# A change to a kernel

A Trainium2 kernel in Tile. Each change is traced through the code before it is run; then its result is given, and at the end why.

## The inputs

From the reference program:

~~~python
D_MODEL = 2048
BATCH = 1
SEQ = 256
DEPTH = 1
EPS = 1e-6
D_MIX = 2 * D_MODEL
CONV_WIDTH = 4
LRU_WIDTH = D_MIX // 2
LRU_HEADS = 16
LRU_HEAD_DIM = LRU_WIDTH // LRU_HEADS
LRU_C = 8.0
SSD_WIDTH = D_MIX - LRU_WIDTH
SSD_HEAD_DIM = 64
SSD_HEADS = SSD_WIDTH // SSD_HEAD_DIM
SSD_GROUPS = 4
HEADS_PER_GROUP = SSD_HEADS // SSD_GROUPS
SSD_STATE = 128
SSD_CHUNK = 128
SSD_GN = SSD_GROUPS * SSD_STATE
XBC_WIDTH = SSD_WIDTH + 2 * SSD_GN
O_LRU_GATE = 0
O_LRU_X = O_LRU_GATE + LRU_WIDTH
O_SSD_Z = O_LRU_X + LRU_WIDTH
O_SSD_XBC = O_SSD_Z + SSD_WIDTH
O_SSD_DT = O_SSD_XBC + XBC_WIDTH
IN_WIDTH = O_SSD_DT + SSD_HEADS
PEER_HEADS = 8
PEER_KEYS = 128
PEER_EXPERTS = PEER_KEYS * PEER_KEYS
PEER_TOPK = 16
PEER_QDIM = 256
PEER_HALF = PEER_QDIM // 2
PEER_BLOCK = 128
kernel_name = "hybrid_rglru_ssd_peer_adaln"
~~~

The reference program's inputs, by name, type and shape:

~~~text
x: float32 [1, 256, 2048]
c: float32 [1, 2048]
w_ada: float32 [1, 2048, 12288]
b_ada: float32 [1, 12288]
norm1_g: float32 [1, 2048]
w_in: float32 [1, 2048, 9248]
lru_conv_w: float32 [1, 4, 2048]
lru_conv_b: float32 [1, 2048]
lru_w_a: float32 [1, 16, 128, 128]
lru_b_a: float32 [1, 16, 128]
lru_w_i: float32 [1, 16, 128, 128]
lru_b_i: float32 [1, 16, 128]
lru_lambda: float32 [1, 2048]
ssd_conv_w: float32 [1, 4, 3072]
ssd_conv_b: float32 [1, 3072]
ssd_dt_bias: float32 [1, 32]
ssd_a_log: float32 [1, 32]
ssd_d: float32 [1, 32]
ssd_norm_g: float32 [1, 2048]
w_out: float32 [1, 4096, 2048]
norm2_g: float32 [1, 2048]
peer_w_q: float32 [1, 2048, 2048]
peer_sub_keys: float32 [1, 8, 2, 128, 128]
peer_u: float32 [1, 16384, 2048]
peer_v: float32 [1, 16384, 2048]
final_norm_g: float32 [2048]
~~~

## The kernel

This version passes the check below. Parts that the changes do not touch are left out, as marked.

~~~python
import math
from contextlib import ExitStack
import concourse.bass as bass
import concourse.tile as tile
from concourse import mybir
from concourse._compat import with_exitstack
FT = mybir.dt.float32
FR = mybir.dt.float32r
F16 = mybir.dt.float16
F8 = mybir.dt.float8e4
U32 = mybir.dt.uint32
I32 = mybir.dt.int32
AF = mybir.ActivationFunctionType
OP = mybir.AluOpType
AX = mybir.AxisListType
T = 256
D = 2048
# ... lines 18 to 29 stand in the diff
SX = 80
GD = 3
RL = (4, 8, 12, 17, 18, 19, 20, 24)
ADA_SSD, ADA_LRU, ADA_OUT = 0.65, 1.1, 0.74
N0 = 12
NQ = 4
NG = 8
ETILES = [72]
for _g in range(4):
    ETILES += [64 + _g, 32 + 4 * _g, 68 + _g, 48 + 4 * _g, 33 + 4 * _g, 49 + 4 * _g, 50 + 4 * _g,
               34 + 4 * _g, 51 + 4 * _g, 35 + 4 * _g]
ETILES += [3, 16, 17, 18, 19, 20, 21, 22, 4, 5, 6, 7, 23]
for _g in range(2, 4):
    ETILES += [4 * _g + _i for _i in range(4)] + [16 + 4 * _g + _i for _i in range(4)]
for _n, _p in enumerate((3, 5, 7)):
    ETILES.insert(_p, _n)
KORDER = list(range(16, 32)) + list(range(16))
COLS = {}
_off = 0
for _n, _w in (("c", 16), ("b_ada", 96), ("g1", 16), ("g2", 16), ("lcw", 64), ("lcb", 16),
               ("lba", 16), ("lbi", 16), ("lam", 16), ("scw", 96), ("scb", 24), ("dtb", 1),
               ("alog", 1), ("dsk", 16), ("sng", 16)):
    COLS[_n] = (_off, _w)
    _off += _w
NCOL = _off
@with_exitstack
def hybrid_kernel(ctx, tc, xT, cols, w_ada, w_in, lru_w, w_o1, w_o2, w_q, keys, u_t, v_t, fng, out):
    nc = tc.nc
    pe, act, dve, pool, sp = nc.tensor, nc.scalar, nc.vector, nc.gpsimd, nc.sync
    ctx.enter_context(tc.manual_schedule())
    const = ctx.enter_context(tc.tile_pool(name="const", bufs=1))
    psum = ctx.enter_context(tc.tile_pool(name="psum", bufs=1, space=bass.MemoryType.PSUM))
    wp = ctx.enter_context(tc.tile_pool(name="wp", bufs=1))
    keep = ctx.enter_context(tc.tile_pool(name="keep", bufs=1))
    mixs = ExitStack()
    mix = mixs.enter_context(tc.tile_pool(name="mix", bufs=1))
    def bank(n):
        return psum.tile([128, 512], FT, name=f"b{n}")
    pair = keep.tile([128, 8, 256], FT, name="X01")
    def xbuf(i):
        return pair[:, 4 * i:4 * i + 4] if i < 2 else keep.tile([128, 4, 256], FT, name=f"X{i}")
    def bc(ap, *shape):
        return ap.to_broadcast(list(shape))
    cc = const.tile([128, NCOL], FT, name="cc")
    sp.dma_start(cc, cols)
    def col(name, i=0, n=1):
        o, w = COLS[name]
        return cc[:, o + i:o + i + n]
    ident = const.tile([128, 128], FT, name="ident")
    mask = mix.tile([128, 128], FT, name="mask")
    ones = const.tile([128, 128], FT, name="ones")
    epsc = const.tile([128, 48], FT, name="epsc")[:, 0:1]
    dve.memset(ones, 1.0)
    dve.memset(epsc, EPS)
    pool.affine_select(ident, ones, pattern=[[-1, 128]], compare_op=OP.is_equal, fill=0.0,
                       base=0, channel_multiplier=1)
    pool.affine_select(mask, ones, pattern=[[1, 128]], compare_op=OP.is_ge, fill=0.0,
                       base=0, channel_multiplier=-1)
    items = []
    for q in range(4):
        for n in range(0, N0, 2):
            items.append(w_in[n:n + 2, :, q * 512:(q + 1) * 512].rearrange("e p c -> p e c"))
    for n in range(N0, NE):
        for h in range(2):
            items.append(w_in[n][:, h * 1024:(h + 1) * 1024])
    korder = KORDER
    items.extend(w_o1[n] for n in range(32))
    items.extend(w_o2[d][:, q * 1024:(q + 1) * 1024] for d in range(8) for q in range(4))
    for q in range(4):
        for n in range(0, NQ, 2):
            items.append(w_q[n:n + 2, :, q * 512:(q + 1) * 512].rearrange("e p c -> p e c"))
    for e in range(NQ, 16):
        for h in range(2):
            items.append(w_q[e][:, h * 1024:(h + 1) * 1024])
    n_x = (len(items) + SX) // 4 * 4
    n_r = n_x + 4
    assert len(items) % 2 == 0
    for n in range(J1 // 4):
        for kp in range(8):
            if len(items) < n_r:
                items.append(u_t[4 * n:4 * n + 4, :, kp * 256:(kp + 1) * 256].rearrange("j p c -> p j c"))
            else:
                j, c = 4 * n + 2 * (kp % 2), kp // 2 * 512
                items.append(u_t[j:j + 2, :, c:c + 512].rearrange("j p c -> p j c"))
    n_alt = len(items)
    items.extend(u_t[J1 + jj][:, h * 1024:(h + 1) * 1024] for jj in range(JD) for h in range(2))
    items.extend(v_t[J1 + jj][:, h * 1024:(h + 1) * 1024] for h in range(2) for jj in range(JD))
# ... lines 117 to 119 left out
    def raw_slot(n):
# ... lines 121 to 123 left out
        if q == 2 and len(two8) < 3:
            two8.append(wp.tile([128, 2, 1024], FT, name="raw", tag="hl3"))
# ... lines 126 to 141 left out
    def issue_split():
        n = st["split"]
        if n < len(items) and (n < n_x + 3 or n - 3 < st["use"]):
# ... lines 145 to 153 left out
            los.append((o, r))
# ... lines 155 to 167 left out
    def defer(f, d=0):
        stages[d].append(f)
    def mid():
        fs = stages.pop(0)
        stages.append([])
# ... lines 173 to 195 left out
    def softplus(o, x, t):
# ... lines 197 to 203 left out
        for d in (11, 9, 7, 5, 3, 1):
            ops.append(lambda: dve.tensor_mul(t[2], t[2], t[1]))
            ops.append(lambda d=d: dve.tensor_scalar(t[2], t[2], 2.0 / d, None, op0=OP.add))
        ops.append(lambda: dve.tensor_mul(t[2], t[2], t[0]))
        ops.append(lambda: dve.scalar_tensor_tensor(o, x, 0.0, t[2], op0=OP.max, op1=OP.add))
# ... lines 209 to 347 left out
    def ada_step(slot):
# ... lines 349 to 361 left out
        if k == 15:
# ... lines 363 to 373 left out
            pedue.append((slot + 2, fin))
# ... lines 375 to 383 left out
    def conv(o, ps, w, bcol, after=None):
# ... lines 385 to 595 left out
    def lru_scan(b):
        def s1():
# ... lines 598 to 613 left out
        return [(None, s1, 0), (None, lambda: defer(s4, 1), 0)]
# ... lines 615 to 810 left out
    for d in range(8, 16):
# ... lines 812 to 834 left out
        if d == 8:
            bg.extend(x2_rows(tb, q) for q in range(2) for tb in range(2))
            bg2.extend((None, scaled(k), 0) for k in range(4))
            bg2.append((None, shift, 0))
# ... lines 839 to 926 left out
    pr = ctx.enter_context(tc.tile_pool(name="pr", bufs=1))
    tk = pr.tile([128, 8192], FT, name="tk")
    s1 = ctx.enter_context(tc.tile_pool(name="s1", bufs=1))
# ... lines 930 to 940 left out
    qT = pr.tile([128, 16, 256], FT, name="qT", tag="W0")
    kT = pr.tile([128, 16, 128], FT, name="kT", tag="W1")
# ... lines 943 to 948 left out
    for tb in range(2):
        a = s1.tile([128, 2128 if tb == 0 else 1800], FT, name=f"ts{tb}")
        TK.append(dict(v16=a[:, 0:256].rearrange("p (e k) -> p e k", e=16),
# ... lines 952 to 959 left out
    ohr = s1.tile([128, 2048], FT, name="ohr")
# ... lines 961 to 964 left out
    adga = ohr[:, 0:512]
    ohbs = [pairs(ohr[:, 512 + 8 * JD * i:512 + 8 * JD * (i + 1)].bitcast(F16), 2, JD) for i in range(3)]
    iota = ohr[:, 1664:1680]
    iT = ohr[:, 1680:1808].bitcast(F16)
    jT = ohr[:, 1808:1936].bitcast(F16)
    tcon = ohr[:, 1936:1968].bitcast(F16).rearrange("p (f a b) -> p f a b", f=2, a=2)
# ... lines 971 to 977 left out
    LV = tab[:, 512:512 + 8 * GL].bitcast(U32).rearrange("p (b g m) -> p b g m", b=2, g=4)
    LW = tab[:, 512 + 8 * GL:512 + 16 * GL].bitcast(U32).rearrange("p (b g m) -> p b g m", b=2, g=4)
    vx = pr.tile([128, D], FT, name="vx")
    S0 = pr.tile([128, D], FT, name="S0")
    lsm = pr.tile([128, 112], FT, name="lsm")
# ... lines 983 to 989 left out
    def list_tile():
        x = s1.tile([128, 2128], FT, name="lists", tag="ts0")
        LS["fld"] = x[:, 0:512].bitcast(F16).rearrange("p (f t) -> p f t", f=NF)
        LS["q16"], LS["m16"] = x[:, 512:640].bitcast(F16), x[:, 640:768].bitcast(F16)
        LS["ix"], LS["mx"] = (x[:, a:b].bitcast(F16).rearrange("p (i q) -> p i q", q=2)
                              for a, b in ((768, 896), (896, 896 + GL)))
        o = 896 + 32
        for i in range(2):
            LS["E", i] = pairs(x[:, o:o + 4 * GL].bitcast(F16), GL)
            o += 4 * GL
            LS["mv", i] = pairs(x[:, o:o + 4 * NF * GL].bitcast(F16), NF, GL)
            o += 4 * NF * GL
        assert o <= 2128 and GL <= 32
        LS["eg"] = [pairs(x[:, 928 + 4 * JD * i:928 + 4 * JD * (i + 1)].bitcast(F16), JD) for i in range(2)]
        for k, n in (("ix", 128), ("mx", GL)):
# ... lines 1005 to 1009 left out
    def gbank():
        gbk.append(gbk.pop(0))
# ... lines 1012 to 1050 left out
    def fin_steps():
# ... lines 1052 to 1108 left out
                e = tt[:, 0, s]
                act.activation(jT[:, s], p[:, 128:256], AF.Copy)
                act.activation(iT[:, s], p[:, 0:128], AF.Copy)
                act.activation(e, p[:, 0:128], AF.Copy)
                act.activation(gT[:, s], p[:, 256:384], AF.Copy)
                act.activation(fld[:, 2, s], p[:, 256:384], AF.Copy, scale=GSCALE)
                dve.scalar_tensor_tensor(eV[:, s], p[:, 128:256], 128.0, e, op0=OP.mult, op1=OP.add)
                dve.scalar_tensor_tensor(fld[:, 3, s], p[:, 256:384], GSCALE, fld[:, 2, s],
                                         op0=OP.mult, op1=OP.subtract)
            dve.tensor_scalar(V[0], jT, float(JA), None, op0=OP.is_lt)
            dve.tensor_scalar(V[2], jT, float(J1), None, op0=OP.is_lt)
            dve.tensor_tensor(V[1], V[2], V[0], op=OP.subtract)
            dve.memset(tt[:, 1], 1.0)
            dve.memset(tt[:, 1].rearrange("p (b t) -> p b t", t=32)[:, :, 0:1], 0.0)
        def p_pe():
            for i in range(2):
                P[i] = p = gbank()
                pe.matmul(p[:, 0:256], tri, V[i], start=True, stop=True)
                pe.matmul(p[:, 256:512], oneh, V[i], start=True, stop=True)
        def p_ew():
            for i in range(2):
                p, n, inc = P[i], tt[:, 2 + i], tt[:, 4 + i]
                act.activation(n, p[:, 256:512], AF.Copy)
                dve.tensor_tensor_scan(inc, tt[:, 1], n, 0.0, op0=OP.mult, op1=OP.add)
                dve.tensor_tensor(n, inc, n, op=OP.subtract)
                dve.tensor_tensor(tt[:, 6 + i], p[:, 0:256], n, op=OP.add)
            for f, x in enumerate((iT, jT)):
                v = lambda y: y.rearrange("p (b t) -> p b t", t=32)
                dve.tensor_tensor(v(LS["fld"][:, f]), v(x),
                                  bc(tcon[:, f].rearrange("p a b -> p (a b)")[:, None, :], 128, 8, 32), op=OP.add)
        def p_ew2():
            pa, pb, pos, pu = tt[:, 6], tt[:, 7], tt[:, 8], tt[:, 9].bitcast(U32)
            mu, qu, qf, x = tt[:, 10].bitcast(U32), tt[:, 11].bitcast(U32), tt[:, 12], tt[:, 13]
            dve.tensor_tensor(pos, pa, V[0], op=OP.mult)
            dve.scalar_tensor_tensor(x, pb, 128.0 * GA, V[1], op0=OP.add, op1=OP.mult)
            dve.tensor_tensor(pu, pos, x, op=OP.add)
            dve.tensor_scalar(mu, pu, 7, None, op0=OP.logical_shift_right)
            dve.tensor_scalar(qu, pu, 127, None, op0=OP.bitwise_and)
            dve.tensor_copy(LS["m16"], mu)
            dve.tensor_copy(qf, qu)
            dve.scalar_tensor_tensor(pos, pa, 128.0 * GA, V[0], op0=OP.is_ge, op1=OP.mult)
            dve.scalar_tensor_tensor(x, V[2], -1.0, pos, op0=OP.add, op1=OP.subtract)
            dve.scalar_tensor_tensor(LS["q16"], x, 1000.0, qf, op0=OP.mult, op1=OP.add)
            dve.scalar_tensor_tensor(x, pb, 128.0 * GB, V[1], op0=OP.is_ge, op1=OP.mult)
            dve.tensor_tensor(x, x, pos, op=OP.add)
        def p_ew3():
            dve.tensor_tensor(gT, gT, tt[:, 13], op=OP.mult)
            for i, g in enumerate((GA, GB)):
                dve.tensor_reduce(flag[:, 1 + i:2 + i], tt[:, 4 + i], axis=AX.X, op=OP.max)
                dve.tensor_scalar(flag[:, 3 + i:4 + i], flag[:, 1 + i:2 + i], 128.0 * g, None, op0=OP.is_gt)
            dve.tensor_tensor(flag[:, 0:1].bitcast(U32), flag[:, 3:4], flag[:, 4:5], op=OP.max)
        dec = [[(None, dec_a(tb, u), 1.0) for u in range(4)] + [(None, dec_b(tb), 1.3)] for tb in range(2)]
        return ([(None, soft, 1.8), (None, expo, 0.3)] + dec[0] + [(None, soft2, 1.2)] + dec[1]
                + [(None, None, 1.0), (t_pe, t_ew, 2.0), (None, None, 1.6), (p_pe, p_ew, 1.5), (None, p_ew2, 1.5)]
                + [(None, lambda: [prep() for _ in range(2)], 2.0), (None, None, 2.2)]), [(None, p_ew3, 1.0), (None, first_rows, 0)]
    def q_evac(e, p):
        if e < NQ:
            act.activation(qT[:, e, :], p, AF.Identity, bias=shq[:, e:e + 1])
            dve.tensor_add(qT[:, e, :], qT[:, e, :], pf[e // 2][:, (e % 2) * 256:(e % 2) * 256 + 256])
        else:
            halves(qT[:, e, :], p)
        if e % 4 == 3:
            bg.extend([(None, None, 1.6)] * (e == 3) + sub_steps(e // 4))
        if e == 15:
            f1, f2 = fin_steps()
            bg.extend(f1)
            bg.extend(l_step(0, n) for n in range(5))
            bg.extend(f2)
            bg.extend(l_step(0, n) for n in range(5, 16))
            bg.append((None, lambda: (l_dec(0), ready()), 2.0))
            bg.append((None, None, 1.5))
            bg.extend(l_step(1, n) for n in range(16))
            bg.append((None, lambda: (l_dec(1), sq.update(lists=False)), 2.0))
            bg.extend(g_step(n) for n in range(32))
    gt = {"n": 0, "ld": 0, "fin": 0}
    sq = {"n": 0, "it": 0, "w": 0, "g": 0, "gel": 0, "made": 0, "on": False, "lists": False, "stored": [False] * 2,
          "ready": False, "rows7": 0, "five": False, "last": -9, "all": 0}
    def gate2_load():
        n = gt["ld"]
        gt["ld"] += 1
# ... lines 1189 to 1195 stand in the diff
        q, k = divmod(n, 16)
        if n >= 64 or (k == 0 and gt["fin"] < q - 1):
            return
        while gt["ld"] < n + 6:
# ... lines 1200 to 1206 stand in the diff
        gt["n"] += 1
        if k == 15:
            a = gt["a"]
            P = {}
            def fin():
                gt["fin"] += 1
                P[0] = p = gbank()
                for i in range(4):
                    pe.matmul(p[:, i:i + 1], a[:, i * 128:(i + 1) * 128], ones[:, 0:1], start=True, stop=True)
            def add():
                dve.tensor_add(mod[:, 5, 4 * q:4 * q + 4], P[0][:, :4], col("b_ada", 80 + 4 * q, 4))
            pedue.append((gt["slot"] + 3, lambda: (fin(), defer(add))))
    for e in range(NQ):
        defer(lambda e=e: q_evac(e, pq[e // 2][:, (e % 2) * 256:(e % 2) * 256 + 256]), e // 2)
    for e in range(NQ, 16):
        p = bank((4, 5, 2)[(e - NQ) % 3])
        tile_h2(p, 1.5, first=4 if e == NQ else 0)
        defer(lambda e=e, p=p: q_evac(e, p))
        if e == 14:
            for _ in range(5):
                gate2_load()
    Wt = []
    gpend, gw, lb = [], [], {}
    chunks = [(b, n) for b in range(2) for n in range(16)] + [(None, n) for n in range(32)]
    oq = [0]
    def prep():
        k = oq[0]
        oq[0] += 1
        tb, n = chunks[k]
        a = ohs[:, k % 4]
        s = slice(n * NG, (n + 1) * NG) if tb is None else slice(tb * 128 + n * NG, tb * 128 + (n + 1) * NG)
        def v(x):
            return x[:, s].rearrange("p (t q) -> p t q", q=2)[:, :, None, :]
        if tb is None:
            x, y, e, o, f, ey = iT, jT, LS["eg"][n % 2], ohbs[n % 3], (2, 3), LS["ix"][:, J1:]
        else:
            x, y, e, o, f, ey = LS["q16"], LS["m16"], LS["E", n % 2], LS["mv", n % 2], range(NF), LS["mx"]
        w = e.shape[2]
        dve.tensor_tensor(a, bc(LS["ix"][:, None], 128, NG // 2, 128, 2), bc(v(x), 128, NG // 2, 128, 2),
                          op=OP.is_equal)
        dve.tensor_tensor(e, bc(ey[:, None], 128, NG // 2, w, 2), bc(v(y), 128, NG // 2, w, 2), op=OP.is_equal)
        for i, k in enumerate(f):
            dve.tensor_tensor(o[:, :, i], e, bc(v(LS["fld"][:, k]), 128, NG // 2, w, 2), op=OP.mult)
        gpend.append((a, o))
    def l_step(tb, n):
        def l_pe():
            a, o = gpend.pop(0)
            if n == 0:
                lb[tb] = bank(3)[:, :4 * NF * GL].rearrange("p (b f) -> p b f", b=4)
            for t in range(NG):
                pe.matmul(lb[tb][:, n // 4], a[:, t // 2, :, t % 2],
                          o[:, t // 2, :, :, t % 2].rearrange("p f m -> p (f m)"),
                          start=(n % 4 == 0 and t == 0), stop=(n % 4 == 3 and t == NG - 1), skip_group_check=True)
        def l_ew():
            if n < 14:
                prep()
            elif tb == 0:
                prep()
            elif n == 15:
                for _ in range(3):
                    prep()
# ... lines 1268 to 1274 stand in the diff
        u0, u1, t0, t1 = (r(i) for i in range(4))
        i0, j0, e, x = u0, u1, r(2, False), r(3, False)
        dve.tensor_copy(u0, p[:, :, 0])
        dve.tensor_copy(u1, p[:, :, 1])
        act.activation(LG[:, tb], p[:, :, 2], AF.Copy)
        dve.tensor_scalar(t0, u0, 7, None, op0=OP.logical_shift_right)
        dve.tensor_scalar(i0, u0, 127, None, op0=OP.bitwise_and)
        dve.tensor_scalar(t1, u1, 7, None, op0=OP.logical_shift_right)
        dve.tensor_scalar(j0, u1, 127, None, op0=OP.bitwise_and)
        dve.scalar_tensor_tensor(LC[:, tb], t1, 16.0, t0, op0=OP.mult, op1=OP.add)
        dve.scalar_tensor_tensor(e, j0, 128.0, i0, op0=OP.mult, op1=OP.add)
        dve.tensor_scalar(x, LC[:, tb], 1.0, float(1 << 22), op0=OP.is_lt, op1=OP.mult)
        dve.tensor_tensor(e, e, x, op=OP.add)
        dve.tensor_copy(LV[:, tb], e)
        for i, (a, b, x1, o) in enumerate(((0, GA, EA, 0), (GA, GL, EB, EA))):
            dve.scalar_tensor_tensor(x[:, :, a:b], LC[:, tb, :, a:b], float(x1), e[:, :, a:b], op0=OP.mult, op1=OP.add)
            dve.scalar_tensor_tensor(LW[:, tb, :, a:b], x[:, :, a:b], float((128 * tb - 32) * x1 - o),
                                     bc(cg[:, i, :, None], 128, 4, b - a), op0=OP.add, op1=OP.add)
        dve.tensor_tensor(LG[:, tb], p[:, :, 3], LG[:, tb], op=OP.add)
    def g_step(n):
        def g_pe():
            if not Wt:
                Wt.extend(pr.tile([128, JD // 2, 256], FT, name="Wt", tag=f"W{b}") for b in range(2))
            a, o = gpend.pop(0)
            pv = gbank()[:, :NG * 2 * JD].rearrange("p (t s j) -> p t s j", t=NG, s=2)
            for t in range(NG):
                pe.matmul(pv[:, t].rearrange("p s j -> p (s j)"), a[:, t // 2, :, t % 2],
                          o[:, t // 2, :, :, t % 2].rearrange("p s j -> p (s j)"), start=True, stop=True)
            W = [(Wt[b][:, :, n * NG:(n + 1) * NG].rearrange("p j t -> p t j"),
                  pv[:, :, :, b * JD // 2:(b + 1) * JD // 2]) for b in range(2)]
            for w, p in W:
                act.activation(w, p[:, :, 0], AF.Copy, scale=1.0 / GSCALE)
            gw.append(W)
        def g_ew():
            for w, p in gw.pop(0):
                dve.scalar_tensor_tensor(w, p[:, :, 1], 1.0 / GSCALE, w, op0=OP.mult, op1=OP.add)
            if n < 29:
                prep()
        return g_pe, g_ew, 1.2
    dram = ctx.enter_context(tc.tile_pool(name="ad", bufs=1, space=bass.MemoryType.DRAM))
    ads2 = [dram.tile([T, x], FT, name=f"ad{i}") for i, x in enumerate((EA, EB))]
    g2d = dram.tile([1, D], FT, name="g2d")
    qb = [None]
    def u_quad(n, pay):
        if qb[0] is None and sq["rows7"]:
            x = (2 * n) % 3
            qb[0] = [(x, 3), ((x + 1) % 3, (x + 2) % 3)]
        ps = [bank(x) for x in (qb[0][n % 2] if qb[0] else ((2 * n) % 3, (2 * n + 1) % 3))]
        for kp in range(8):
            w = take().rearrange("p s (j k i) -> p s j k i", j=4, k=2)
            for kk, tb in ((0, 0), (1, 0), (0, 1), (1, 1)):
                    k = 2 * kp + kk
                    o = ps[tb].rearrange("p (j i) -> p j i", j=4)
                    hh, hl_ = (h2[:, k, i, tb * 128:(tb + 1) * 128] for i in range(2))
                    pe.matmul(o, hh, w[:, 0, :, kk], start=(k == 0), stop=False)
                    pe.matmul(o, hl_, w[:, 0, :, kk], start=False, stop=False)
                    pe.matmul(o, hh, w[:, 1, :, kk], start=False, stop=(k == 15))
            if kp == 7:
                t = keep.tile([128, 2, 512], FT, name="X2")
                for tb in range(2):
                    act.activation(t[:, tb], ps[tb], AF.Copy)
                def store():
                    a, j = (ads2[0], n) if 4 * n < JA else (ads2[1], n - JA // 4)
                    act.dma_start(
                        a[:, j * 512:(j + 1) * 512].rearrange("(b p) e -> p b e", b=2), t)
                    if n == JA // 4 - 1:
                        sq["stored"][0] = True
                    elif n == J1 // 4 - 1:
                        sq["seam"] = sq["tk"] + 4
                defer(store)
            issue_split()
            mid()
            bg_pay(pay)
            it = 8 * n + kp
            sq["at"] = it
            pe_due(it)
            gt["slot"] = it
            if it < 48 or it % 2 == 0:
                gate2_tick()
            if sq["five"] and gt["n"] == 64:
                sq["five"] = False
                add_row(vx)
                if sq["ready"]:
                    v_feed(1)
            if sq["ready"] and not sq["on"] and sq["stored"][0] and gt["n"] == 64 and not pedue:
                open_sparse()
            if sq["on"] and not (bg or bg2 or any(stages)) and sq["rows7"] < 9:
                sq["rows7"] += 1
                if sq["rows7"] == 1:
                    add_row(s1.tile([128, D], FT, name="vq5", tag="ohr"))
# ... lines 1365 to 1370 left out
    Wz = pr.tile([128, NW, 4, 32], FT, name="Wz")
    LG = pr.tile([128, 2, 4, GL], FT, name="LG")
    LC = pr.tile([128, 2, 4, GL], FT, name="LC")
    pool.memset(wA, 0.0)
    quads = ([(0, m) for m in range(GA)] + [(1, m) for m in range(GL)] + [(0, m) for m in range(GA, GL)])
    free, buf, wt, rt, mt = [], {}, {}, {}, {}
    def add_row(x):
        pool.memset(x, 0.0)
        free.append(x)
# ... lines 1380 to 1391 left out
    def w_feed(k=99):
        while k and sq["w"] < 4 * min(NQD, sq["n"] + 4):
# ... lines 1394 to 1396 left out
            i = int(m >= GA)
# ... lines 1398 to 1411 left out
            a, z = wA[:, 4 * (q % 8):4 * (q % 8) + 4], Wz[:, q % NW]
            dve.scalar_tensor_tensor(a, a, 1.0 / GSCALE, LG[:, tb, :, m], op0=OP.mult, op1=OP.mult)
            dve.tensor_tensor(z, z, bc(a[:, :, None], 128, 4, 32), op=OP.mult)
        q = sq["gel"]
        if q >= NQD or q > sq["n"] + 1 or sq["w"] < 4 * q + 4 or sq["it"] < wt[q] + (5 if q == 0 else 6):
            return
        sq["gel"] += 1
        wt[q] = sq["it"]
        tb, m = quads[q]
        a, z = wA[:, 4 * (q % 8):4 * (q % 8) + 4], Wz[:, q % NW]
        act.activation(a, a, AF.Gelu_apprx_tanh)
        dve.tensor_tensor(z, bc(iotac[:, None, :], 128, 4, 32), bc(LC[:, tb, :, m, None], 128, 4, 32),
                          op=OP.is_equal)
    def v_quad(q):
        tb, m = quads[q]
        a, b = (0, GA) if tb == 0 and m < GA else (GA, GL) if tb == 0 else (0, GL)
        if m == a:
            for c in range(4):
                sb[c] = bank(4 + c)
        for c in range(4):
            for g in range(4):
                pe.matmul(sb[c][32 * g:32 * g + 32, :], Wz[:, q % NW, g], buf[4 * q + g][:, c * 512:(c + 1) * 512],
                          start=(m == a), stop=(m == b - 1), skip_group_check=True)
        free.extend(buf.pop(4 * q + g) for g in range(4))
        if m == b - 1:
            if b == GA or tb == 1:
                for c in range(4):
                    act.activation((R["t"][:, 1] if tb else S0)[:, c * 512:(c + 1) * 512], sb[c], AF.Copy)
            else:
                for c in range(4):
                    merge(tb, c, sb[c])
    def sparse():
        q = sq["n"]
        if q >= NQD:
            return
        while sq["made"] <= q:
            sq["it"] += 6
            w_feed()
            w_make()
        sq["n"] += 1
        w_feed(1)
        v_quad(q)
        for g in range(4):
            w_feed(1)
            v_feed(1)
    def first_rows():
        for x in range(4):
            add_row(tk[:, x * D:(x + 1) * D])
        add_row(s1.tile([128, D], FT, name="vq4", tag="ts1"))
        sq["five"] = True
    def ready():
        sq["ready"] = True
        v_feed(6)
    def open_sparse():
        gbk[:] = [3]
        a = 8 * NU - sq["at"] - 1
        sq.update(on=True, a=a, all=a + 4 * JD)
        w_feed(4)
    def tick():
        if not sq["on"]:
            return
        sq["it"] += 1
        sq["tk"] = n = sq.get("tk", 0) + 1
        if n == sq.get("seam"):
            sq["stored"][1] = True
        v_feed()
        w_feed((4 if n < sq.get("seam", 999) or n > sq["seam"] + 8 else 2) if n > 8 else 1)
        w_make()
        q, a = sq["n"], sq["a"] + 12
        due = 1 + (2 * GA - 1) * (n - 6) // (a - 6) if n <= a else 2 * GA + (NQD - 2 - 2 * GA) * (n - a) // (sq["all"] - a)
        if (q < due and n >= sq["last"] + 2 and sq["made"] > q and sq["g"] >= 4 * q + 4
                and sq["it"] >= max(rt[q] + 3, mt[q] + 2)):
            sq["last"] = n
            sparse()
    Wl, ob, sb, R = {}, {}, {}, {}
    xt, xw = [], []
    vq = [(h, jj) for h in range(2) for jj in range(JD)]
    vst = {"q": 0}
    def u_slot(jj):
        p = bank(jj % 2)
# ... lines 1492 to 1498 stand in the diff
            def gelu():
                act.activation(t, t, AF.Gelu_apprx_tanh)
                defer(lambda: dve.tensor_tensor(w, w, t, op=OP.mult))
            defer(gelu)
        defer(ev)
    def wsplit():
        n = vst["q"]
        if n < len(vq):
            h, jj = vq[n]
            b, r = divmod(jj, JD // 2)
            if n == 0:
                xw.append(keep.tile([128, 2, 2, 256], FR, name="X2"))
            t = xw[0][:, n % 2]
            split_to(t[:, 0], t[:, 1], Wt[b][:, r, :])
            Wl[h, jj] = t
            vst["q"] += 1
    def v_slot(h, jj):
        if jj == 0:
            for n in range(4):
                ob[n] = bank((n + 2) % 4)
        if (h, jj) not in Wl:
            wsplit()
        wsplit()
        w = Wl[h, jj]
        v = take()
        for tb in range(2):
            s = slice(tb * 128, (tb + 1) * 128)
            for i, k in ((0, 0), (1, 0), (0, 1)):
                for c in range(2):
                    pe.matmul(ob[tb * 2 + c], w[:, i, s], v[:, k, c * 512:(c + 1) * 512],
                              start=(jj == 0 and (i, k) == (0, 0)), stop=(jj == JD - 1 and k == 1))
        if jj == JD - 1:
            for tb in (1, 0):
                for c in range(2):
                    merge(tb, 2 * h + c, ob[tb * 2 + c])
        issue_split()
        mid()
    rf = const.tile([128, 2, 5], FT, name="rf")
    def rows_load(n):
        if n == 0:
            sp.dma_start(R["t"][:, 2], x2d[128:256, :])
        elif n == 1:
            sp.dma_start(R["t"][:, 3], bass.AP(tensor=g2d.tensor, offset=g2d.offset, ap=[[0, 128], [1, D]]))
        elif n == 2:
            sp.dma_start(R["t"][:, 0], x2d[:128, :])
        elif n < 7:
            s = slice((n - 3) * 512, (n - 2) * 512)
            for y, x, g in ((1, R["t"][:, 1], 2), (0, S0, 0)):
                dve.tensor_tensor(x[:, s], x[:, s], R["t"][:, 3, s], op=OP.mult)
                dve.tensor_tensor(R["t"][:, y, s], R["t"][:, g, s], x[:, s], op=OP.add)
        else:
            sp.dma_start(R["t"][:, 2], bass.AP(tensor=fng.tensor, offset=fng.offset, ap=[[0, 128], [1, D]]))
    def merge(tb, c, ps):
        s = slice(c * 512, (c + 1) * 512)
        dve.tensor_tensor(ps, ps, R["t"][:, 3, s], op=OP.mult)
        a = R["t"][:, tb, s]
        dve.tensor_tensor(a, a, ps, op=OP.add)
        R[tb, c] = R.get((tb, c), tb) + 1
        if R[tb, c] == 2:
            act.activation(ps, a, AF.Square, accum_out=rf[:, tb, c:c + 1])
            if c < 2 and tb == 0:
                pool.tensor_tensor(a, a, R["t"][:, 2, s], op=OP.mult)
    def final(tb):
        a, fn, rows = R["t"][:, tb], R["t"][:, 2], out[tb * 128:(tb + 1) * 128, :]
        for c in range(2 * tb):
            s = slice(c * 512, (c + 1) * 512)
            dve.tensor_tensor(a[:, s], a[:, s], fn[:, s], op=OP.mult)
        q = rf[:, tb, 4:5]
        dve.tensor_reduce(q, rf[:, tb, 0:4], axis=AX.X, op=OP.add)
        act.activation(q, q, AF.Sqrt, scale=1.0 / D, bias=epsc)
        dve.reciprocal(q, q)
        for c in (2, 3):
            s = slice(c * 512, (c + 1) * 512)
            dve.scalar_tensor_tensor(a[:, s], a[:, s], q, fn[:, s], op0=OP.mult, op1=OP.mult)
            if c == 2:
                act.activation(a[:, :1024], a[:, :1024], AF.Copy, scale=q)
                sp.dma_start(rows[:, :1024], a[:, :1024])
            sp.dma_start(rows[:, s], a[:, s])
    NU = J1 // 4
    for n in range(NU):
        if n == 1:
            gbk[:] = [6, 7, 4, 5]
        u_quad(n, 1.0)
        if n == NU - 1:
            bg_flush()
# ... lines 1584 to 1590 stand in the diff
        u_slot(jj)
    mid()
    mid()
    mid()
# ... lines 1595 to 1601 stand in the diff
        sp.dma_start(g2, bass.AP(tensor=g2d.tensor, offset=g2d.offset, ap=[[0, 128], [1, D]]))
        for tb in range(2):
            sp.dma_start(rt_[:, tb], x2d[128 * tb:128 * tb + 128, :])
        dve.memset(x, 0.0)
        dve.memset(sl, 0.0)
        for tb in range(2):
            b = [bank(c) for c in range(4)]
            for t in range(128):
                g, m = divmod(t, 32)
                k = 128 * tb + t
                dve.tensor_copy(ef, eV[:, k:k + 1])
                dve.tensor_scalar(oa, ef, float(EA), float(1 << 22), op0=OP.is_ge, op1=OP.mult)
                dve.scalar_tensor_tensor(ew[0], ef, float(k * EA), oa, op0=OP.add, op1=OP.add)
                dve.tensor_scalar(oa, oa, -1.0, float((1 << 22) + k * EB - EA), op0=OP.mult, op1=OP.add)
                dve.tensor_tensor(ew[1], oa, ef, op=OP.add)
                for i in range(2):
                    pool.indirect_dma_start(w, None, adf[i], bass.IndirectOffsetOnAxis(ap=ew[i], axis=0),
                                            bounds_check=T * (EA, EB)[i] - 1, oob_is_err=False)
                pool.indirect_dma_start(x, None, vf, bass.IndirectOffsetOnAxis(ap=eV[:, k:k + 1], axis=0),
                                        bounds_check=E1 - 1, oob_is_err=False)
                act.activation(w, w, AF.Gelu_apprx_tanh)
                dve.tensor_tensor(z[:, 32:33], w, gT[:, k:k + 1], op=OP.mult)
                for c in range(4):
                    pe.matmul(b[c][32 * g:32 * g + 32, :], z[:, 32 - m:64 - m], x[:, c * 512:(c + 1) * 512],
                              start=(m == 0), stop=(m == 31), skip_group_check=True)
            for c in range(4):
                s = slice(c * 512, (c + 1) * 512)
                dve.tensor_tensor(b[c], b[c], g2[:, s], op=OP.mult)
                dve.tensor_tensor(rt_[:, tb, s], rt_[:, tb, s], b[c], op=OP.add)
            sp.dma_start(x2d[128 * tb:128 * tb + 128, :], rt_[:, tb])
    wsplit()
    R["t"] = keep.tile([128, 4, D], FT, name="H")
    rv = nc.values_load(flag[0:1, 0:1].bitcast(U32), min_val=0, max_val=1,
                        skip_runtime_bounds_check_because="the comparison gives 0 or 1")
    tc.mark_branch_hint_location("spill", hint="LikelyTaken", engines=[
        mybir.EngineType.PE, mybir.EngineType.DVE, mybir.EngineType.Activation, mybir.EngineType.Pool, mybir.EngineType.SP])
    with tc.If(rv > 0, label="spill"):
        spill()
    for h in range(2):
        for jj in range(JD):
            v_slot(h, jj)
            if h == 0 and jj in RL:
                rows_load(RL.index(jj))
            tick()
    while sq["n"] < NQD - 1:
        tick()
        sparse()
    mid()
    mid()
    while sq["made"] < NQD:
        sq["it"] += 6
        w_feed()
        w_make()
    final(1)
    sparse()
    final(0)
def _layout(inp):
    import numpy as np
    def a(n):
        return np.asarray(inp[n])
    def colmaj(v):
        v = np.asarray(v)
        return v.reshape(-1, 128).T
    def pad128(v):
        o = np.zeros((128, 1), np.float32)
        o[:v.shape[0], 0] = v
        return o
    C = np.ascontiguousarray
    f = {}
    f["xT"] = C(a("x")[0].T.reshape(16, 128, T).transpose(1, 0, 2))
    b_ada = a("b_ada")[0].reshape(6, D)
    secs = (1, 0, 2, 4, 3, 5)
    conv = lambda w: w.T.reshape(-1, 128, 4).transpose(1, 0, 2).reshape(128, -1)
    parts = {
        "c": colmaj(a("c")[0]),
        "b_ada": np.concatenate([colmaj(b_ada[s]) for s in secs], 1),
        "g1": colmaj(a("norm1_g")[0]), "g2": colmaj(a("norm2_g")[0]),
        "lcw": conv(a("lru_conv_w")[0]), "lcb": colmaj(a("lru_conv_b")[0]),
        "lba": a("lru_b_a")[0].T, "lbi": a("lru_b_i")[0].T, "lam": colmaj(a("lru_lambda")[0]),
        "scw": conv(a("ssd_conv_w")[0]), "scb": colmaj(a("ssd_conv_b")[0]),
# ... lines 1682 to 1716 left out
~~~

## The check

Each version is built for the chip and then run in the instruction-level simulator with its race detector on. The run must end, and the outputs must be finite and agree with the reference within bounds. A version can fail by a data race, a semaphore race, a deadlock, NaN or inf, wrong values, a read of memory that it has not written, or a refusal by the build. The simulator fills memory that was never written with NaN and refuses most reads of bytes that still belong to an earlier tile. Tile gives a tile its slot at its first write; tiles of one tag take their slots in the order in which the code first writes them, while other ready work may be reordered; a deadlock over slots is found when the kernel is built.

## Change 1, to the kernel above

~~~diff
--- before.py
+++ after.py
@@ -18,12 +18,12 @@
 KD = D // 128
 EPS = 1e-6
 NE = 73
-JD = 28
+JD = 32
 J1 = 128 - JD
 E1 = J1 * 128
 GSCALE = 4096.0
 JA = 44
-GA, GB = 12, 15
+GA, GB = 12, 14
 GL = GA + GB
 NQD = 2 * GL
 NF = 4
@@ -1189,7 +1189,7 @@
         if n < 64:
             q, k = divmod(n, 16)
             i = n % 6
-            gt[n] = vx[:, i * 512:(i + 1) * 512] if i < 2 else S0[:, (i - 2) * 512:(i - 1) * 512]
+            gt[n] = vx[:, i * 512:(i + 1) * 512] if i < 4 else S0[:, (i - 4) * 512:(i - 3) * 512]
             sp.dma_start(gt[n], w_ada[k * 128:(k + 1) * 128, 5 * D + q * 512:5 * D + (q + 1) * 512])
     def gate2_tick():
         n = gt["n"]
@@ -1200,7 +1200,7 @@
             gate2_load()
         w = gt.pop(n)
         if k == 0:
-            gt["a"] = pr.tile([128, 512], FT, name="adgx", tag="xt") if q % 2 else adga
+            gt["a"] = S0[:, 1024:1536] if q % 2 else adga
             dve.tensor_scalar(gt["a"], w, cact[:, 0:1], None, op0=OP.mult)
         else:
             dve.scalar_tensor_tensor(gt["a"], w, cact[:, k:k + 1], gt["a"], op0=OP.mult, op1=OP.add)
@@ -1268,7 +1268,7 @@
         return l_pe, l_ew, 1.2
     def l_dec(tb):
         p = lb[tb].rearrange("p b (f m) -> p b f m", f=NF)
-        w = ohr[:, 1184:1184 + 16 * GL]
+        w = ohr[:, 1280:1280 + 16 * GL]
         def r(i, u=True):
             y = w[:, 4 * GL * i:4 * GL * (i + 1)]
             return (y.bitcast(U32) if u else y).rearrange("p (g m) -> p g m", g=4)
@@ -1492,7 +1492,7 @@
         tile_h2(p, after=tick)
         def ev():
             if not xt:
-                xt.append(pr.tile([128, 2, 256], FT, name="xt"))
+                xt.append(s1.tile([128, 2, 256], FT, name="xt", tag="ts0"))
             t = xt[0][:, jj % 2]
             halves(t, p)
             w = Wt[jj // (JD // 2)][:, jj % (JD // 2), :]
@@ -1584,7 +1584,7 @@
             assert gt["n"] == 64 and not pedue and len(gpend) == 0 and sq["rows7"] > 6
             g2p = gbank()[:16, :128]
             pe.transpose(g2p, mod[:, 5], ident)
-            g2r = pr.tile([128, 512], FT, name="g2r", tag="xt")[:16, :128]
+            g2r = s1.tile([128, 512], FT, name="g2r", tag="ts0")[:16, :128]
             act.activation(g2r, g2p, AF.Copy)
             sp.dma_start(g2d.rearrange("o (k p) -> (o k) p", p=128), g2r)
     for jj in range(JD):
@@ -1595,7 +1595,7 @@
     def spill():
         rt_ = R["t"]
         x, g2 = rt_[:, 2], rt_[:, 3]
-        sl = pr.tile([128, 512], FT, name="sl", tag="xt")
+        sl = s1.tile([128, 512], FT, name="sl", tag="ts0")
         z, w = sl[:, 0:64], sl[:, 64:65]
         ew = [sl[:, 65 + i:66 + i].bitcast(U32) for i in range(2)]
         ef, oa = sl[:, 67:68], sl[:, 68:69]
~~~

### Trace

1. The hunks, in order.
 - Constants: `JD` 28→32, `GB` 15→14. J1 becomes 96, GL 26, NQD 52, NU 24.
 - `gate2_load`: four of six staging slots in `vx`, two in `S0[:, 0:1024]`.
 - `gate2_tick`: the odd accumulator moves from `pr` tag `xt` to `S0[:, 1024:1536]`.
 - `l_dec`: scratch `w` moves to `ohr[:, 1280:1280 + 16 * GL]`.
 - `xt`, `g2r`, `sl`: from `pr` tag `xt` to `s1` tag `ts0`.

2. Shapes that follow JD and GL. `pv` takes `NG * 2 * JD` = 8·2·32 = 512 fp32, exactly one 2 KiB bank. `lb` takes 4·4·26 = 416. In `list_tile`, `o` starts at 928 and grows twice by 104 + 416, ending at 1968, so `assert o <= 2128` holds, as does GL ≤ 32. `LS["eg"]` ends at 928 + 2·128 = 1184. J1/4 = 24 and JA/4 = 11 are whole. The u and v items add 24·8 + 4·32, an even number. These close on arithmetic.

3. Space. `Wt` is `[128, JD // 2, 256]` = 4096 floats. Tag W0 already holds `qT` with 4096 floats. Tag W1 held max(2048, 3584) = 3584 floats and now holds 4096, a growth of 2048 bytes. Tag `xt` in `pr`, 512 floats, disappears, which returns 2048 bytes. `ts0` is sized at 2128 floats and the new tiles need 512. `LG` and `LC` shrink. Among the printed allocations the sum does not grow.

4. Gate staging. With `i = n % 6`, n = 0..3 uses `vx` 0:2048; n = 4 uses `S0` 0:512; n = 5 uses `S0` 512:1024; n = 6 returns to `vx` 0:512. In a middle trip, n = 20 has i = 2, `vx` 1024:1536. The last, n = 63, has i = 3, `vx` 1536:2048. None meets `S0` 1024:1536. Could the odd accumulator be overwritten before its matmuls read it? q = 1 and q = 3 share it, and `gt["fin"] < q - 1` holds q = 3 until two `fin` calls have been made, which includes q = 1. The DMA write and its readers are accesses of tiles that Tile orders. `add_row(vx)` waits for `gt["n"] == 64`, and `S0` is otherwise written in `v_quad`, after `open_sparse` has required 64 and no `pedue`. The move closes there.

5. Tag `ts0`. Its tiles are, in order, `ts0` for TK[0], `lists`, then `g2r`, `xt`, `sl`. Could `g2r` wait for ever on `lists`? Its first write comes after `bg_flush()` and behind `len(gpend) == 0`, so every `prep` reading LS has been written by then. `xt` is first written in the `ev` of the first `u_slot`, after the store that reads `g2r`. `sl` is written in `spill()`, after the three `mid()` calls have drained the deferred gelu and multiply. Each predecessor's accessors precede its successor; no cycle appears.

6. `ohr` layout, by columns. `adga` 0:512. `ohbs` starts at 512 with 8·32 = 256 per buffer, so 512:1280 for three. `iota` is 1664:1680, `iT` 1680:1808, `jT` 1808:1936, `tcon` 1936:1968. Before the change `ohbs` ended at 1184 and `w` covered 1184 + 16·27 = 1616, below 1664. Now `w` covers 1280 + 16·26 = 1696. It runs 32 columns past 1664: all of `iota`, and the first 16 floats of `iT`, which are 32 fp16 values, tokens 0 to 31.

7. Are those columns truly written? `r(i)` takes `w[:, 104 * i:104 * (i + 1)]`. r(0) is 1280:1384, r(1) 1384:1488, r(2) 1488:1592, r(3) 1592:1696. `t1` and `x` are r(3), laid out `(g m)` with four groups of 26. `dve.tensor_scalar(t1, u1, 7, ...)` writes all 104, and so does `dve.tensor_scalar(x, LC[:, tb], ...)`. The pair of `x[:, :, a:b]` writes over 0:12 and 12:26 covers them again. Columns 1680:1696 are group 3, m 10 to 25. They end with fp32 values of `LC * x1 + e`, whose 16-bit halves are not the indices stored in `iT`.

8. Is `iT` still needed then? Count the preps. The pipeline entry runs two. `l_step(0, n)` runs one for each of 16 n, giving 18. `l_dec(0)` is queued after them. `l_step(1, n)` runs 14 for n < 14, giving 32, and three at n = 15, giving 35. So chunks 32, 33, 34, that is `(None, 0..2)`, are prepared after `l_dec(0)`, and chunk `(None, 3)` is prepared in `g_step(0)`'s `g_ew`, after `l_dec(1)` as well.

9. What do those preps read? With `tb is None`, `x, y = iT, jT` and `s = slice(n * 8, (n + 1) * 8)`. For n = 0..3 that is tokens 0..31, exactly the overwritten halves. n = 4 begins at token 32, column 1696, and is intact; n = 31 is intact too. No printed line between `l_dec(0)` and those preps rewrites `iT`; the only printed writer is `act.activation(iT[:, s], p[:, 0:128], AF.Copy)` in `t_ew`, queued earlier in `f1`.

10. Effect. `a` is the `is_equal` one-hot over the 128 i keys. A half that is no integer in range matches nothing, and another matches a wrong key. `g_pe` then forms `Wt` for tokens 0..31 from this `a`, so gates of the experts with j ≥ 96 are lost or misplaced for 32 of 256 tokens. `u_slot` multiplies them by gelu and `v_slot` adds them to the output. A NaN pattern in a half only makes the comparison false, so the product stays finite. The accesses are of one tile, `ohr`, so Tile orders them: no race, and the bytes were written within the same tile, so no refused read.

11. Remaining places. `iota` is overwritten too, and no printed line reads it. RL's last entry, 24, is below 32. `assert ... sq["rows7"] > 6` depends on pacing that is partly left out, with 192 slots in place of 200; the printed lines do not show it failing.

12. Forecast. The overlap of `l_dec`'s scratch with `iT` occurs on every schedule, since both the write and the later reads are in program order on the same tile. It should show as finite but wrong outputs for the first 32 tokens. The pacing assertion is only a possibility.

Verdict before the run: it gives wrong values (chance of passing: 4 in 100).

### Result

The version produced NaN or inf.

~~~text
NonfiniteError: ohr_7794 has 1152 nan elements, 0.87890625%
~~~

## Trying a fix

Steps 6 to 9 found this: `w` reaches 1696 and leaves fp32 bytes in `iT`. `ohr_7794` has 1152 NaN of 131072 elements, 128·1024, the broadcast `v(iT)` in `prep`; 1152/128 is nine halves. Step 10 wrongly tolerated them. The repair must fit `w` below 1664 while `ohbs` holds pending chunks.

~~~diff
--- before.py
+++ after.py
@@ -1269,10 +1269,11 @@
     def l_dec(tb):
         p = lb[tb].rearrange("p b (f m) -> p b f m", f=NF)
-        w = ohr[:, 1280:1280 + 16 * GL]
+        w = ohr[:, 1280:1280 + 12 * GL]
         def r(i, u=True):
             y = w[:, 4 * GL * i:4 * GL * (i + 1)]
             return (y.bitcast(U32) if u else y).rearrange("p (g m) -> p g m", g=4)
-        u0, u1, t0, t1 = (r(i) for i in range(4))
-        i0, j0, e, x = u0, u1, r(2, False), r(3, False)
+        u0, u1, t0 = (r(i) for i in range(3))
+        t1 = LW[:, tb]
+        i0, j0, e, x = u0, u1, r(2, False), r(1, False)
         dve.tensor_copy(u0, p[:, :, 0])
         dve.tensor_copy(u1, p[:, :, 1])
~~~

Three scratch arrays of 104 columns end at 1592, clear of `iota` and `iT`. `t1` rests in `LW[:, tb]`, U32 and the same shape, until `LC` is formed; the later pair rewrites every element. `x` takes the bytes of `u1`, whose last read forms `e` first. No space is added. The build got past its assertions, so what remains is a later fault in the sparse pacing or in left-out lines that depend on JD or GL. Chance of passing: 80 in 100.

The patched version passed the check.

The pass confirms that the scratch was the fault; the patched version was not run on a chip. The patch cures it: `w` ends at 1592, with `t1` in `LW[:, tb]` and `x` over `u1`. It adds one more write and read of `LW` and gives up no part of the change. The cause's "must fit `w` below 1664" is too strong: any columns free during both `l_dec` calls would do. The printed code shows no other place to mend.

## Why change 1 failed

The rule comes from the code: Tile orders accesses to one tile but does not keep apart the meanings of hand-placed slices, so scratch may not cover columns whose old values a later instruction still reads, here the indices that `prep` takes. Before the change, `w` ended at 1616, below `iota` and `iT`. A chip would be harmed too, since the overwritten indices give wrong one-hot rows and gates whether or not NaN appears; not run.

The trace in hindsight. Steps 6 to 9 found the overlap and the late readers. Step 10 drew the wrong outcome: "A NaN pattern in a half only makes the comparison false, so the product stays finite." Nothing printed shows the comparison or the product to be otherwise; the error is to conclude that the run would go on. It assumed that a NaN counts only if it reaches a result. The check counts NaN as a failure of its own, the message reports it in the tile `ohr` and not in an output, and `prep` reads the damaged halves directly as an operand.

Step 7 already had the fp32 values in `x`. Their low halves are parts of an fp32 mantissa, and any with bits 14 to 10 set and a nonzero rest is an fp16 NaN. One chunk reads 8 halves on each of 128 partitions, 1024 patterns of which 512 are low halves, so some such pattern was likely. Step 12 carried the same error into "finite but wrong", and the verdict into "wrong values". Step 4 also named too few writers of `S0`: `rows_load` writes it as well, but only in the `v_slot` loop, after the gate staging has ended, so its conclusion stands.

The possible `rows7` assertion of step 11 did not occur; the patched version has the same line and passes.

To carry over. When a size constant changes, or a hand-placed slice grows or moves within a shared tile, add up its end against the next named column range and its later readers. If fp32 words land under an fp16 view that is read later, some of the halves may be NaN patterns, and the check can then fail at that read before any output is compared.
